# A change to a kernel

A Trainium2 kernel in raw Bass. Each change is traced through the code before it is run; then its result is given, and at the end why.

## The inputs

From the reference program:

~~~python
D_MODEL = 1024
BATCH = 1
SEQ = 256
DEPTH = 2
GRID_W = 64
CTX_LEN = 256
RET_HEADS = 4
RET_DK = 128
RET_DV = 256
RET_CHUNK = 128
RET_GAMMA_EXP0 = 5
NA_HEADS = 8
NA_DH = 64
NA_KH_MAX = 8
NA_KW = 16
FOU_GROUPS = 4
FOU_DG = 128
N_BRANCH = 3
D_FF = 2816
ROPE_BASE = 10000.0
LN_EPS = 1e-6
RET_QK_W = RET_HEADS * RET_DK
RET_V_W = RET_HEADS * RET_DV
NA_W = NA_HEADS * NA_DH
FOU_W = FOU_GROUPS * FOU_DG
SPLIT_SIZES = (RET_QK_W, RET_QK_W, RET_V_W, RET_V_W, NA_W, NA_W, NA_W, FOU_W, N_BRANCH * D_MODEL)
SPLIT_POINTS = tuple(sum(SPLIT_SIZES[:i + 1]) for i in range(len(SPLIT_SIZES) - 1))
D_IN = sum(SPLIT_SIZES)
DEEPNORM_ALPHA = (2 * DEPTH) ** 0.25
DEEPNORM_BETA = (8 * DEPTH) ** -0.25
kernel_name = 'hybrid_retention_natten_fnet_prefix_trunk'
~~~

The reference program's inputs, by name, type and shape:

~~~text
x: float32 [1, 256, 1024]
c: float32 [1, 1024]
ctx: float32 [1, 256, 1024]
c_ctx: float32 [1024]
ada_w: float32 [2, 1024, 9216]
ada_b: float32 [2, 9216]
ln_w: float32 [2, 3, 1024]
ln_b: float32 [2, 3, 1024]
ffa_w1: float32 [2, 1024, 2816]
ffa_w3: float32 [2, 1024, 2816]
ffa_w2: float32 [2, 2816, 1024]
mix_w_in: float32 [2, 1024, 8192]
ret_decay_logit: float32 [2, 2, 4]
ret_gn_w: float32 [2, 1024]
ret_gn_b: float32 [2, 1024]
ret_w_out: float32 [2, 1024, 1024]
na_rpb: float32 [2, 8, 15, 31]
na_w_out: float32 [2, 512, 1024]
fou_w_out: float32 [2, 512, 1024]
mix_w_o: float32 [2, 1024, 1024]
ffb_w1: float32 [2, 1024, 2816]
ffb_w3: float32 [2, 1024, 2816]
ffb_w2: float32 [2, 2816, 1024]
~~~

## The kernel

This version passes the check below. Parts that the changes do not touch are left out, as marked.

~~~python
import itertools
from contextlib import ExitStack
import concourse.bass as bass
from concourse import mybir
F32 = mybir.dt.float32
F32R = mybir.dt.float32r
ALU = mybir.AluOpType
ACT = mybir.ActivationFunctionType
AXX = mybir.AxisListType.X
P = 128
D = 1024
KD = D // P
SEQ = CTX = 256
TOK = SEQ + CTX
NT = TOK // P
LT = SEQ // P
DEPTH = 2
FF = 2816
KF = FF // P
GRID_W = 64
ROWS = SEQ // GRID_W
RH, DK, DV = 4, 128, 256
NH, DH = 8, 64
# ... lines 24 to 29 stand in the diff
C_NQ, C_NK, C_NV, C_FU, C_GT = 3072, 3584, 4096, 4608, 5120
RING = 4
TAIL = RING
UN = 1024
SUBS = 3 * DEPTH
# ... lines 35 to 47 left out
def ret_steps(l):
    first = [(r, 0, SEQ) for r in (*range(KD), *range(12, 16), *range(8, 12))]
# ... lines 50 to 54 left out
        for _ in range(ROPE_AT.count(n)):
# ... lines 56 to 59 left out
    at, u = {}, 0
    def put(name, n):
        nonlocal u
        at[name] = u
# ... lines 64 to 66 left out
        two = 2 if l < DEPTH - 1 else 1
# ... lines 68 to 80 left out
def trunk(nc, io, out):
    AT = plan()
    END = AT["end"]
    ctx = ExitStack()
    with ctx:
        def sem(name):
            return ctx.enter_context(nc.semaphore(name))
        def sb(name, shape, dt=F32, scope=ctx):
            return scope.enter_context(nc.sbuf_tensor(name, shape, dt))
        ps = ctx.enter_context(nc.psum_tensor("ps", [P, 8, 512], F32))
        adaT = sb("adaT", [P, DEPTH, 72])
        modT = sb("modT", [P, 2, 2, KD, 2])
# ... lines 93 to 99 stand in the diff
        lgt = sb("lgt", [P, DEPTH * 2 * RH])
        small = sb("small", [P, 6, DEPTH * 2 * RH])
        meanr = sb("meanr", [P, P], F32R)
        c2 = sb("c2", [P, 2, KD])
        st = sb("st", [P, 2, 2, 12])
        mv = sb("mv", [P, 2, NT, 4])
# ... lines 106 to 124 left out
        with Scope() as s:
# ... lines 126 to 128 left out
            pad = tA[0:NH * RPB_R, 0, 0:DEPTH * TAB].rearrange("p (l c) -> p l c", l=DEPTH)
        with Scope() as s:
            acch = sb("acch", [P, 2, D], F32R, scope=s)
            sb("before_accl", [P, 2, D], scope=s)
            accl = sb("accl", [P, 2, D], F32R, scope=s)
        with Scope() as s:
            rv = sb("rv", [P, NT, RH * DV], scope=s)
            dist = sb("dist", [P, 4, 2, SEQ], scope=s)
        with Scope() as s:
            fu = sb("fu", [P, FG, TOK], scope=s)
# ... lines 139 to 145 stand in the diff
        sb("low", [P, 6, D])
        with Scope() as ffn:
            g = sb("g", [P, KF, TOK], scope=ffn)
            sgf = sb("sgf", [P, 2, TOK], scope=ffn)
            stage_f = (sb("stage_h_f", [P, TAIL, SEQ], F32R, scope=ffn), sb("stage_l_f", [P, TAIL, SEQ], F32R, scope=ffn))
        with Scope() as mix:
            rgz = sb("rgz", [P, KD, TOK], scope=mix)
            with Scope() as s:
# ... lines 154 to 158 left out
                sb("before_dft", [P, 768], scope=s)
                dft_d = sb("dft_d", [P, 2 * P], scope=s)
                dft_n = sb("dft_n", [P, 2, 2, SEQ], scope=s)
            with Scope() as s:
                stage_m = (sb("stage_h_m", [P, KD, SEQ], F32R, scope=s), sb("stage_l_m", [P, KD, SEQ], F32R, scope=s))
                wo_x = sb("wo_x", [P, RING, 2, UN], F32R, scope=s)
# ... lines 165 to 180 stand in the diff
            sem(n) for n in ("c_in", "ident_in", "const_in", "pad_zero", "pad_in", "tab_in", "dist_in", "dft_in", "adab_in")]
        x_in, ctx_in, tables_set, c_turned, c_sig, c_silu = [sem(n) for n in ("x_in", "ctx_in", "tables_set", "c_turned", "c_sig", "c_silu")]
        scale_copied, shift_turned, shift_taken, shift_ctx = [sem(n) for n in ("scale_copied", "shift_turned", "shift_taken", "shift_ctx")]
        lg_abs, lg_exp, lg_ready = sem("lg_abs"), sem("lg_exp"), sem("lg_ready")
        ada_loaded = [sem(f"ada_loaded{i}") for i in range(AR)]
        ada_step, adab_turned, adab_copied, adab_ready = [sem(n) for n in ("ada_step", "adab_turned", "adab_copied", "adab_ready")]
        acc_hi, acc_lo, mean_ready = sem("acc_hi"), sem("acc_lo"), sem("mean_ready")
        gbias_in, first_mm, ada_mm, mod_taken, gate_ready, mods_ready = [sem(n) for n in ("gbias_in", "first_mm", "ada_mm", "mod_taken", "gate_ready", "mods_ready")]
        y_tile, ln_in, post_stat, post_rstd, x_ready = [sem(n) for n in ("y_tile", "ln_in", "post_stat", "post_rstd", "x_ready")]
        pre_stat, pre_rstd, pre_norm, h_turned, h_mod, h_hi, h_lo = [
            sem(n) for n in ("pre_stat", "pre_rstd", "pre_norm", "h_turned", "h_mod", "h_hi", "h_lo")]
        k_hi, k_lo, h_mod_act = sem("k_hi"), sem("k_lo"), sem("h_mod_act")
        y_half, h_mod_vec, slot_free = sem("y_half"), sem("h_mod_vec"), sem("slot_free")
        ff_sig, ff_gate, ff_mul = sem("ff_sig"), sem("ff_gate"), sem("ff_mul")
        stage_hi, stage_lo = sem("stage_hi"), sem("stage_lo")
        in_copied, rv_copied, nv_copied = sem("in_copied"), sem("rv_copied"), sem("nv_copied")
        rg_sig, rg_silu = sem("rg_sig"), sem("rg_silu")
        rope_swapped, rope_done = sem("rope_swapped"), sem("rope_done")
        dec_arg, dec_exp, dec_ready = sem("dec_arg"), sem("dec_exp"), sem("dec_ready")
        rv_tile, nv_tile, r_score, r_prob, r_out, r_sq, r_raw, r_var, r_vare, r_rstd, r_spread, r_taken, r_fin = [
# ... lines 201 to 207 stand in the diff
        g_sig, g_sum = sem("g_sig"), sem("g_sum")
        dve_step, pool_step = sem("dve_step"), sem("pool_step")
        stored = sem("stored")
        def tiles(i):
            return NT if i < SUBS - 2 else LT
# ... lines 213 to 263 left out
        def mid(l):
            return TOK if l < DEPTH - 1 else SEQ
# ... lines 266 to 273 left out
            return sum((KF if j % 3 != 1 else KD) * (2 if both(j) else 1) for j in range(i))
        RET = [len(ret_steps(l)) for l in range(DEPTH)]
# ... lines 276 to 297 stand in the diff
            return [(i, 2)] + ([(i + 1, 0), (i + 1, 1)] if i + 1 < SUBS else [])
        def ada0(i):
# ... lines 300 to 310 left out
        MERGE_ADA = KD + 2
        MERGE_PACE = ((2, 2, 2, 0, 3, 3, 2, 0), (2, 2, 2, 2, 2, 2, 2, 0))
# ... lines 313 to 325 stand in the diff
            def unit(u, src):
                if u >= N_FIRST + RING:
                    sp.wait_ge(w_split, u - RING + 1)
                elif u >= RING:
                    sp.wait_ge(unit_done, u - RING + 1)
                s = u % RING
                k = src.shape[1]
                sp.dma_start(raw[:, s, :].rearrange("p (k n) -> p k n", k=k), src).then_inc(loaded[s], 16)
            def ada_load(i, n):
                s, w = chunks(i)[n // KD]
                kt, m = n % KD, ada0(i) + n
                if m >= AR:
                    sp.wait_ge(ada_step, ada_ops[m - AR + 1])
                sp.dma_start(araw[:, m % AR, :], io["ada_w"][s // 3, kt * P:(kt + 1) * P, bass.ds((s % 3 * 3 + w) * D, D)])\
                  .then_inc(ada_loaded[m % AR], 16)
            def gate_bias(i):
                if i:
                    sp.wait_ge(gate_ready, gate_halves(i))
                c = (i % 3 * 3 + 2) * D
                sp.dma_start(gbias[:], io["ada_b"][i // 3, c:c + D].partition_broadcast(P)).then_inc(gbias_in, 16)
            def rows(w, c0, n, k0=0, k1=KD):
                return w[k0 * P:k1 * P, bass.ds(c0, n)].rearrange("(k p) n -> p k n", p=P)
            sp.dma_start(crow[:, 0], io["c"].rearrange("a (k p) -> (a k) p", p=P)).then_inc(c_in, 16)
            sp.dma_start(crow[:, 1], io["c_ctx"].rearrange("(k p) -> k p", p=P)).then_inc(c_in, 16)
# ... lines 350 to 352 left out
            def ln_params(i):
                if i % 3 == 1:
                    sp.wait_ge(unit_done, AT["wo", i // 3])
                    sp.wait_ge(g_sum, 5 + 40 * (i // 3 + 1))
                elif i >= 1:
                    sp.wait_ge(x_ready, post0(i))
                sp.dma_start(lnw[:], io["ln_w"][i // 3, i % 3].partition_broadcast(P)).then_inc(ln_in, 16)
                sp.dma_start(lnb[:], io["ln_b"][i // 3, i % 3].partition_broadcast(P)).then_inc(ln_in, 16)
            def ffn(i):
# ... lines 362 to 367 left out
                for q, (p, lo, hi) in enumerate(ffn_steps(i)):
# ... lines 369 to 371 left out
                        ada_load(i, n)
                    issued = upto
# ... lines 374 to 380 stand in the diff
                ln_params(i)
                u = AT["w2", i]
# ... lines 383 to 385 left out
            def mixer(l):
# ... lines 387 to 400 left out
                for gi, c0 in enumerate((C_NK, C_NQ)):
                    for j in range(4):
                        unit(u + 4 * gi + j, rows(win, c0 + j * P, P))
                for j in range(4):
                    unit(AT["nv", l] + j, rows(win, C_NV, 512, 2 * j, 2 * j + 2))
                    if j:
# ... lines 407 to 414 stand in the diff
                    c = mm * P
                    v = u + 5 * mm
                    unit(v, rows(win, c + C_GT, P))
                    unit(v + 1, rows(io["ret_w_out"][l], c, P))
                    unit(v + 2, rows(win, c + (C_GT + D), P))
                    unit(v + 3, rows(io["na_fou_w_out"][l], c, P))
# ... lines 421 to 423 left out
                for q in range(KD):
                    unit(AT["wo", l] + q, rows(io["mix_w_o"][l], 0, D, q, q + 1))
                ln_params(i)
            for l in range(DEPTH):
                ffn(3 * l)
# ... lines 429 to 438 stand in the diff
            A = nc.scalar
            def rounded(u):
# ... lines 441 to 445 left out
                A.activation(w_home(u)[0], raw[:, s, :], ACT.Copy).then_inc(w_rounded, 1)
            def normalise(i, t):
# ... lines 448 to 450 left out
                A.activation(tB[:, t % 2], x[:, t], ACT.Identity, scale=mv[:, 1, t, 2:3],
                             bias=mv[:, 1, t, 3:4]).then_inc(pre_norm, 1)
            def modulated(i, t, ks):
# ... lines 454 to 460 left out
                for k in ks:
                    ins = A.activation(tB[:, t % 2, k * P:(k + 1) * P], y[:, k], ACT.Identity, scale=modT[:, i % 2, 1, k, s:s + 1],
                                       bias=modT[:, i % 2, 0, k, s:s + 1])
# ... lines 464 to 473 left out
            def high(i, t):
# ... lines 475 to 547 left out
            def ffn(i):
                u, m = AT["w13", i], ff0(i)
                B, steps = in_banks(i), ffn_steps(i)
                for q, (p, lo, hi) in enumerate(steps):
# ... lines 552 to 559 left out
                    A.activation(sgf[:, j, lo:hi], ps[:, B[2 * j], lo:hi], ACT.Sigmoid).then_inc(ff_sig, 1)
# ... lines 561 to 564 left out
                    if q == GATE_STEP[i + 1 < SUBS] - 1:
                        if i == 0:
                            A.activation(meanr[:], mean256[:], ACT.Copy).then_inc(mean_ready, 1)
                        for st in range(streams(i)):
                            act.wait_ge(ada_step, ada_ops[ada0(i) + KD] - streams(i) + st + 1)
                            A.activation(acch[:, st], acc[:, st], ACT.Copy).then_inc(acc_hi, 1)
                    rounded(v + 5)
                down(i, AT["w2", i], g, KF)
            def tables(q):
                if HEAD <= q < HEAD + 3:
                    dst, name = ((ropeC, "k_rope_c"), (ropeS, "k_rope_s"), (wmask, "k_wmask"))[q - HEAD]
                    act.dma_start(dst[:], io[name]).then_inc(const_in, 16)
                elif HEAD + 4 <= q < HEAD + 4 + DEPTH:
                    l = q - HEAD - 4
                    act.dma_start(gnw[:, l, :], io["ret_gn_w"][l].rearrange("(k p) -> p k", p=P), allow_slow_non_contiguous=True).then_inc(const_in, 16)
                    act.dma_start(gnb[:, l, :], io["ret_gn_b"][l].rearrange("(k p) -> p k", p=P), allow_slow_non_contiguous=True).then_inc(const_in, 16)
                elif q == HEAD + 4 + DEPTH:
# ... lines 582 to 590 stand in the diff
                    A.activation(small[:, 1], small[:, 0], ACT.Exp, scale=-1.0).then_inc(lg_exp, 1)
            def decay(l, h):
                f, b = 2 * l * RH + h, (2 * l + 1) * RH + h
# ... lines 594 to 598 left out
                A.activation(dec[:, h % 2, 2:4], dist[:, 3], ACT.Exp, scale=small[:, 5, b:b + 1]).then_inc(dec_exp, 1)
            def retention(l):
                items, b = r_items[l], r0[l]
                per = len(items) // RH
                for h in range(1, early(l)):
                    decay(l, h)
                for t, (h, s) in enumerate(items):
# ... lines 606 to 610 left out
                    y = ps[:, 4 + t % 2].rearrange("p (a n) -> p a n", a=2)
                    A.activation(rq2[:, t % 2], y, ACT.Square).then_inc(r_sq, 1)
# ... lines 613 to 619 stand in the diff
                        n = key_n(items[v])
                        act.wait_ge(n_turn, b + v + 1)
                        if v >= 2:
                            act.wait_ge(n_out, b + v - 1)
                        o, y = (a.rearrange("p (a c) -> p a c", c=GRID_W) for a in (probT[:, v % 2, 0:n], ps[:, 2 + v % 2, 0:n]))
                        A.copy(o[:, :, ::-1] if items[v][1] == 0 else o, y).then_inc(n_turnc, 1)
                    if t < len(items):
                        n = key_n(items[t])
                        act.wait_ge(n_max, b + t + 1)
# ... lines 629 to 634 left out
                    if t == len(items):
                        act.wait_ge(n_score, b + len(items))
                        A.copy(oh[:, 0:4, 0:N], rgz[:, 0:4, 0:N]).then_inc(o_hi, 1)
                    if t == len(items) + 4:
# ... lines 639 to 648 stand in the diff
                act.wait_ge(in_copied, 4 + in0[l] + n + 1)
                for a in range(4):
                    b = a ^ 1
                    ins = A.copy(to[a * quarter:(a + 1) * quarter], t[b * quarter:(b + 1) * quarter])
                ins.then_inc(rope_swapped, 1)
            def mixer(l):
                i, N = 3 * l + 1, mid(l)
# ... lines 656 to 669 left out
                act.dma_start(dist[:], io["k_dist"]).then_inc(dist_in, 16)
                act.dma_start(dft_d[:], io["k_dft_d"]).then_inc(dft_in, 16)
                act.dma_start(dft_n[:], io["k_dft_n"]).then_inc(dft_in, 16)
                for p in range(4):
# ... lines 674 to 678 left out
                    A.activation(rp[:, p % 2].rearrange("p a n -> p (a n)").rearrange("p (a n) -> p a n", a=2)[:, :, 0:N],
                                 rgz[:, 2 * p:2 * p + 2, 0:N], ACT.Sigmoid).then_inc(rg_sig, 1)
# ... lines 681 to 689 left out
                for t, (gr, s) in enumerate(f_items[l]):
                    act.wait_ge(f_two, f0[l] + t + 1)
                    A.copy(fh[:, gr, s * SEQ:(s + 1) * SEQ], ps[:, 6 + t % 2, 0:SEQ]).then_inc(f_hi, 1)
                u = AT["na_in", l]
                act.wait_ge(r_fin, r0[l] + len(r_items[l]))
                for h in range(4):
                    load_bias(act, l, h)
                for j in range(8):
                    rounded(u + 4 + j)
                    if j >= 4:
# ... lines 700 to 717 stand in the diff
                    act.wait_ge(unit_done, v + 2 * w + 1)
                    act.wait_ge(g_sum, 40 * l + 5 * mm + 2 * w + 1)
                    A.activation(sg[:, w, 0:N], ps[:, (0 if mm else 7, 2, 5)[w], 0:N], ACT.Sigmoid).then_inc(g_sig, 1)
# ... lines 721 to 734 left out
                down(i, AT["wo", l], rgz, KD)
            act.sem_inc(g_sig, 3)
# ... lines 737 to 743 stand in the diff
                act.dma_start(adarow[:, l, :], io["ada_b"][l].rearrange("(r c) -> r c", c=P)).then_inc(adab_in, 16)
            act.wait_ge(pad_zero, 1)
            for l in range(DEPTH):
                act.dma_start(pad[:, l, 48:48 + RPB_C], io["na_rpb"][l].rearrange("h r c -> (h r) c")).then_inc(pad_in, 16)
# ... lines 748 to 757 left out
        def _(pool):
            G = nc.gpsimd
            steps = [0]
            def link(ins):
                steps[0] += 1
                ins.then_inc(pool_step, 1)
                pool.wait_ge(pool_step, steps[0])
# ... lines 765 to 794 left out
            G.memset(pad, 0.0).then_inc(pad_zero, 1)
            G.memset(mean256[:], 1.0 / DV)
            G.memset(nhalf, -0.5).then_inc(tables_set, 1)
            norm(0, False, True)
            for l in range(DEPTH):
                norm(3 * l + 1, True, True)
                for t in range(len(r_items[l])):
                    pool.wait_ge(r_vare, r0[l] + t + 1)
                    G.tensor_tensor(rve[:, t % 4], rve[:, t % 4], nhalf, ALU.pow).then_inc(r_rstd, 1)
# ... lines 804 to 819 stand in the diff
        @block.vector
        def _(dve):
            V = nc.vector
            steps = [0]
            def link(ins):
                steps[0] += 1
                ins.then_inc(dve_step, 1)
                dve.wait_ge(dve_step, steps[0])
            def f(ap):
                return ap.bitcast(F32)
            def split(u):
# ... lines 831 to 834 left out
                high, low = w_home(u)
                V.tensor_tensor(low, raw[:, s, :], f(high), ALU.subtract).then_inc(w_split, 1)
            def ada(i, n):
                s, w = chunks(i)[n // KD]
                kt, m = n % KD, ada0(i) + n
# ... lines 840 to 1162 left out
            def probs(l, t):
                items, b = r_items[l], r0[l]
                per = len(items) // RH
# ... lines 1166 to 1177 left out
            def retention(l):
                items, b = r_items[l], r0[l]
                per = len(items) // RH
# ... lines 1181 to 1183 left out
                def finish(t):
# ... lines 1185 to 1198 left out
                    ins.then_inc(r_fin, 1)
                for t in range(len(items) + 3):
# ... lines 1201 to 1207 left out
                        variance(t - 1)
                    if t % per == 0 and t < TAIL * per:
# ... lines 1210 to 1229 stand in the diff
                    dve.wait_ge(o_hi, 3 * l + max(p // 2, 1))
                    V.tensor_tensor(ol[:, p:p + n, 0:N], rgz[:, p:p + n, 0:N], f(oh[:, p:p + n, 0:N]), ALU.subtract).then_inc(o_lo, 1)
                for t in range(len(items) + 5):
# ... lines 1233 to 1237 left out
                        low(0, 4)
                    if t == len(items) + 4:
# ... lines 1240 to 1249 stand in the diff
                dve.wait_ge(unit_done, u + 1)
                V.tensor_copy(dst, ps[:, idx % 4, 0:dst.shape[-1]]).then_inc(in_copied, 1)
            def mixer(l):
                i, N = 3 * l + 1, mid(l)
                u = AT["ret_in", l]
                B = in_banks(i)
                for slot in ret_slots(l):
# ... lines 1257 to 1259 left out
                    _, n, r, lo, hi = slot
                    bank = B[n % 4]
# ... lines 1262 to 1377 left out
        def _(pe):
            T = nc.tensor
# ... lines 1380 to 1414 left out
            def first(u):
# ... lines 1416 to 1466 left out
            def project(l):
                i, u, (sh_, sl_) = 3 * l + 1, AT["wo", l], stage_m
                pe.wait_ge(g_sum, 5 + 40 * l + 5 * (KD - 1) + 1)
                for t in range(tiles(i)):
                    c, first, last = t % LT * P, t % LT == 0, t == tiles(i) - 1
# ... lines 1472 to 1546 left out
            def ffn(i):
                u, m = AT["w13", i], ff0(i)
                B, src = in_banks(i), (hh, hl)
# ... lines 1550 to 1584 left out
            def token_form(u, n, width_, tile_done, order, banks_free, between={}):
                kt_per = UN // width_
                def product(k, t):
                    s = (u + k) % RING
                    for kk in range(kt_per):
                        kt = k * kt_per + kk
# ... lines 1591 to 1626 left out
            def retention(l):
                items, b = r_items[l], r0[l]
                def values(t):
# ... lines 1630 to 1633 left out
                    kts = list(range(NT) if s == 0 else range(LT, NT))
# ... lines 1635 to 1659 left out
                pe.wait_ge(rv_copied, NT * l + 2)
                ret_scores(l, 1)
                pe.wait_ge(rv_copied, NT * l + 3)
# ... lines 1663 to 1673 left out
                form_a(AT["fu", l], 0, (hh, hl), mid(l))
                spread(last - 1)
                variance(last)
                pe.wait_ge(in_copied, in0[l] + 1 + RET[l] + 1)
                form_a(AT["fu", l] + 1, 1, (hh, hl), mid(l))
# ... lines 1679 to 1692 stand in the diff
                        pe.wait_ge(n_turnc, b + t - 1)
                    for j in range(key_n(items[t]) // P):
                        w = slice(j * P, (j + 1) * P)
# ... lines 1696 to 1714 stand in the diff
                    if 3 <= t < len(items) + 3:
                        turned(t - 3)
                    if t == len(items):
                        form_a(AT["merge", l], 7, (hh, hl), mid(l))
                    if t >= 4:
                        values(t - 4)
            def mixer(l):
                i, N, src = 3 * l + 1, mid(l), (hh, hl)
# ... lines 1723 to 1728 left out
                B = in_banks(i)
# ... lines 1730 to 1755 left out
                for t in range(len(f_items[l]) + 1):
# ... lines 1757 to 1770 left out
                    if t >= 1:
# ... lines 1772 to 1779 left out
                        ins.then_inc(f_two, 1)
# ... lines 1781 to 1784 left out
                pe.wait_ge(f_lo, f0[l] + len(f_items[l]))
                token_form(AT["nv", l], 4, 512, nv_tile, range(NT), nv_banks,
                           {1 + st: lambda st=st: ada_gates(i, st, (6 - 2 * st, 7 - 2 * st)) for st in range(streams(i))})
                pe.wait_ge(nv_copied, NT * (l + 1))
# ... lines 1789 to 1791 left out
                for mm in range(KD):
# ... lines 1793 to 1797 left out
                    form_a(v + 1, 1, (oh, ol), N, src_at={0: (o_lo, 3 * l + 1), 4: (o_lo, 3 * l + 2), 6: (o_lo, 3 * l + 3)} if mm == 0 else {})
                    pe.wait_ge(g_sig, sgn + 2)
                    form_a(v + 2, 2, src, N)
                    if mm == 3:
# ... lines 1802 to 1808 stand in the diff
                    form_a(v + 4, 5, src, N)
                    if mm == 3 and htiles(i + 1) == NT:
# ... lines 1811 to 1814 left out
            for a in range(2):
                T.transpose(ps[:, 5, a * KD:(a + 1) * KD], crow[:, a], ident[0:KD, 0:KD]).then_inc(c_turned, 1)
            pe.wait_ge(c_silu, 1)
            for u in range(N_FIRST):
                first(u)
                if u == RING - 1:
                    pe.wait_ge(adab_in, 16 * DEPTH)
                    for l in range(DEPTH):
                        T.transpose(ps[:, 6, l * 72:(l + 1) * 72], adarow[:, l, :], ident[0:72, 0:72]).then_inc(adab_turned, 1)
# ... lines 1824 to 1839 left out
                ffn(3 * l + 2)
def constants():
    import numpy as np
# ... lines 1843 to 1849 stand in the diff
        ang = p.astype(f32)[None, :] * freq[:, None]
        for a in range(2):
            rows = slice(half * 2 * q + a * q, half * 2 * q + (a + 1) * q)
            C[rows], S[rows] = np.cos(ang), np.sin(ang)
        S[half * 2 * q:half * 2 * q + q] *= -1
    k["k_rope_c"], k["k_rope_s"] = C, S
# ... lines 1856 to 1873 stand in the diff
_INS = ['x', 'c', 'ctx', 'c_ctx', 'ada_w', 'ada_b', 'ln_w', 'ln_b', 'ffa_w1', 'ffa_w3', 'ffa_w2', 'mix_w_in',
        'ret_decay_logit', 'ret_gn_w', 'ret_gn_b', 'ret_w_out', 'na_rpb', 'mix_w_o',
        'ffb_w1', 'ffb_w3', 'ffb_w2']
def kernel(**inputs):
    import numpy as np
# ... lines 1879 to 1881 left out
    arrays, io = {}, {}
    both = [("na_fou_w_out", np.concatenate([inputs["na_w_out"], inputs["fou_w_out"]], axis=1))]
    for name, a in [(n, inputs[n]) for n in _INS] + both + list(constants().items()):
        a = np.ascontiguousarray(a)
        arrays[f"in_{name}"] = a
        io[name] = nc.dram_tensor(f"in_{name}", a.shape, mybir.dt.from_np(a.dtype), kind="ExternalInput").ap()
# ... lines 1888 to 1891 left out
~~~

## The check

Each version is built for the chip and then run in the instruction-level simulator with its race detector on. The run must end, and the outputs must be finite and agree with the reference within bounds. A version can fail by a data race, a semaphore race, a deadlock, NaN or inf, wrong values, a read of memory that it has not written, or a refusal by the build. The simulator fills memory that was never written with NaN and refuses most reads of bytes that still belong to an earlier tile. The race detector takes semaphore waits and drains, with what follows from them, as order. Queue order serves between TensorE's matmuls and transposes, except in the row-tile case below; on another engine it does not order a compute instruction's write after an earlier compute instruction's read, whatever the distance. It also counts as data races, when nothing orders them, two engines on one PSUM bank and 32-partition quadrant, reads included; two matmuls from different row tiles of one tiling mode into one bank and quadrant; and two Pool instructions in which different Q7 cores both read or both write the same 16 partitions, the cores being counted from each operand's start partition. A wait on an engine's compute instruction covers its earlier compute instructions. Most reads of SBUF or PSUM bytes last written under another tensor's name are refused, padding included.

## Change 1, to the kernel above

~~~diff
--- before.py
+++ after.py
@@ -24,6 +24,10 @@
 FG = 4
 RPB_R, RPB_C = 15, 31
 TAB = 128
+QC, WC = 16, 32
+NQ = GRID_W // QC
+WIN = tuple(min(max(QC * j - 8, 0), GRID_W - WC) for j in range(NQ))
+LOCAL = WC * ROWS
 EPS = 1e-6
 ALPHA = float((2 * DEPTH) ** 0.25)
 C_RQ, C_RK, C_RV, C_RG = 0, 512, 1024, 2048
@@ -93,7 +97,7 @@
         ident = sb("ident", [P, P])
         ropeC = sb("ropeC", [P, SEQ])
         ropeS = sb("ropeS", [P, SEQ])
-        wmask = sb("wmask", [P, GRID_W])
+        wmask = sb("wmask", [P, NQ * WC])
         mean256 = sb("mean256", [P, P])
         gnw = sb("gnw", [P, DEPTH, KD])
         gnb = sb("gnb", [P, DEPTH, KD])
@@ -139,7 +143,7 @@
             fA = sb("fA", [P, 2, 2, 2 * P], scope=s)
         with Scope() as s:
             nk = sb("nk", [P, 4, TOK], scope=s)
-            nv = sb("nv", [P, NT, NH, P], scope=s)
+            nv = sb("nv", [P, NQ + LT, 4 * P], scope=s)
         with Scope() as s:
             oh = sb("oh", [P, KD, TOK], F32R, scope=s)
             sg = sb("sg", [P, 3, TOK], scope=s)
@@ -165,16 +169,16 @@
             fh = sb("fh", [P, FG, TOK], F32R, scope=mix)
             fl = sb("fl", [P, FG, TOK], F32R, scope=mix)
             with Scope() as s:
-                nq = sb("nq", [P, NH, TOK], scope=s)
+                nq = sb("nq", [P, 2, NH // 2, NQ, P], scope=s)
             ah = sb("ah", [P, FG, TOK], F32R, scope=mix)
             al = sb("al", [P, FG, TOK], F32R, scope=mix)
             with Scope() as s:
-                bias = sb("bias", [P, 4, LT, SEQ], scope=s)
+                bias = sb("bias", [P, 4, ROWS, NQ * WC], scope=s)
                 prob = sb("prob", [P, 4, TOK], scope=s)
                 probT = sb("probT", [P, 2, TOK], scope=s)
             with Scope() as s:
                 ol = sb("ol", [P, KD, TOK], F32R, scope=s)
-        tab = nc.dram_tensor("rpb_table", [DEPTH, NH, RPB_R, TAB], F32).ap()
+        tab = nc.dram_tensor("rpb_table", [DEPTH, NH * RPB_R, QC, NQ * WC], F32).ap()
         loaded = [sem(f"loaded{i}") for i in range(RING)]
         w_rounded, w_split, unit_done = sem("w_rounded"), sem("w_split"), sem("unit_done")
         c_in, ident_in, const_in, pad_zero, pad_in, tab_in, dist_in, dft_in, adab_in = [
@@ -201,7 +205,7 @@
             sem(n) for n in ("rv_tile", "nv_tile", "r_score", "r_prob", "r_out", "r_sq", "r_raw", "r_var", "r_vare", "r_rstd", "r_spread", "r_taken", "r_fin")]
         f_one, f_onec, f_two, f_hi, f_lo = [sem(n) for n in ("f_one", "f_onec", "f_two", "f_hi", "f_lo")]
         bias_in = [sem(f"bias_in{i}") for i in range(4)]
-        bias_masked, nq_zero, nv_zero, nq_copied = [sem(n) for n in ("bias_masked", "nq_zero", "nv_zero", "nq_copied")]
+        bias_masked, nq_zero, nv_window, nq_copied = [sem(n) for n in ("bias_masked", "nq_zero", "nv_window", "nq_copied")]
         n_score, n_max, n_exp, n_norm, n_turn, n_turnc, n_out, n_hi, n_lo = [
             sem(n) for n in ("n_score", "n_max", "n_exp", "n_norm", "n_turn", "n_turnc", "n_out", "n_hi", "n_lo")]
         o_hi, o_lo = sem("o_hi"), sem("o_lo")
@@ -276,22 +280,31 @@
         in0 = [0, RET[0] + 8]
         X_UNITS = 16
         r_items = [[(h, s) for h in range(RH) for s in range(2 if l < DEPTH - 1 else 1)] for l in range(DEPTH)]
-        n_items = [[(2 * pr + a, s, q) for pr in range(NH // 2) for s in range(2 if l < DEPTH - 1 else 1) for q in range(LT) for a in range(2)]
-                   for l in range(DEPTH)]
+        n_items = [[(pr, s, j) for pr in range(NH // 2) for s in range(2 if l < DEPTH - 1 else 1) for j in range(NQ)] for l in range(DEPTH)]
         f_items = [[(gr, s) for gr in range(FG) for s in range(2 if l < DEPTH - 1 else 1)] for l in range(DEPTH)]
         r0 = [0, len(r_items[0])]
         n0 = [0, len(n_items[0])]
+        g0 = [0, len(n_items[0]) // NQ]
+        groups = [len(items) // NQ for items in n_items]
         f0 = [0, len(f_items[0])]
         N_CONST = 8
         SCORE_BANKS = (0, 1, 6)
-        def q_slot(h):
-            return 4 * (h % 2) + h // 2
         def streams(i):
             return 2 if tiles(i) == NT else 1
         def early(l):
             return 2 // (len(r_items[l]) // RH)
+        NV_PARTS = [(j, src, max(ROWS * (WIN[j] - w), 0), min(ROWS * (WIN[j] + WC - w), P), max(ROWS * (w - WIN[j]), 0))
+                    for j in range(1, NQ - 1) for src, w in ((0, WIN[0]), (NQ - 1, WIN[-1]))]
+        def out_blocks(y, outs, item, a):
+            pr, s, _ = item
+            p = slice(DH * a, DH * a + DH)
+            if s:
+                y = y[p].rearrange("p (j b q) -> p b j q", b=2, q=DH)[:, a]
+                return y, [o[p, pr, SEQ:TOK].rearrange("p (j q) -> p j q", q=DH) for o in outs]
+            y = y[p].rearrange("p (j b r c) -> p b j r c", b=2, r=ROWS, c=QC)[:, a]
+            return y, [o[p, pr, 0:SEQ].rearrange("p (j c r) -> p j r c", r=ROWS, c=QC) for o in outs]
         def key_n(item):
-            return TOK if item[1] == 0 else CTX
+            return LOCAL + CTX if item[1] == 0 else CTX
         def chunks(i):
             if i < 0:
                 return [(0, 0)]
@@ -313,13 +326,16 @@
         MERGE_LOADS = ((0, 2, 2, 2, 2, 3, 2, 1), (0, 2, 2, 2, 2, 2, 2, 2))
         ada_ops = list(itertools.accumulate((chunk_streams(s, w) for i in range(-1, SUBS) for s, w in chunks(i) for _ in range(KD)),
                                             initial=0))
+        def by_column(tokens, t):
+            n = P // ROWS
+            return tokens[0].rearrange("(r c) d -> c r d", r=ROWS)[t * n:(t + 1) * n]
+        def pad_window(l, j):
+            v = pad[:, l, 48 + WIN[j] - QC * j:48 + WIN[j] - QC * j + WC]
+            return bass.AP(v.tensor, offset=v.offset, ap=[v.ap[0], [1, QC], [1, WC]])
         def load_bias(queue, l, h):
-            for r in range(ROWS):
-                row = (l * NH + h) * RPB_R + 7 - r
-                src = bass.AP(tab.tensor, offset=row * TAB, ap=[[1, GRID_W], [TAB, ROWS], [1, GRID_W]])
-                part = (r % 2) * GRID_W
-                queue.dma_start(bias[part:part + GRID_W, h % 4, r // 2, :].rearrange("p (r c) -> p r c", r=ROWS), src)\
-                     .then_inc(bias_in[h % 4], 16)
+            row = (l * NH + h) * RPB_R + RPB_R // 2 - (ROWS - 1)
+            src = bass.AP(tab.tensor, offset=row * QC * NQ * WC, ap=[[NQ * WC, ROWS * QC], [QC * NQ * WC, ROWS], [1, NQ * WC]])
+            queue.dma_start(bias[DH * (h % 2):DH * (h % 2) + DH, h // 2], src).then_inc(bias_in[h // 2], 16)
         block = ctx.enter_context(nc.Block())
         @block.sync
         def _(sp):
@@ -374,7 +390,7 @@
                     unit(u + 2 * q + 1, rows(w3, p * P, P))
                     if i == 0 and q == 2:
                         for t in range(LT):
-                            sp.dma_start(x[:, LT + t, :], io["ctx"][0, t * P:(t + 1) * P, :]).then_inc(ctx_in, 16)
+                            sp.dma_start(x[:, LT + t, :], by_column(io["ctx"], t)).then_inc(ctx_in, 16)
                     if q == 4:
                         gate_bias(i)
                 assert issued == n_ada
@@ -407,8 +423,9 @@
                         ada_load(i, AR + j - 1)
                 for n in range(AR + 3, MERGE_ADA):
                     ada_load(i, n)
+                sp.wait_ge(r_fin, r0[l] + len(r_items[l]))
+                sp.wait_ge(tab_in, 16 * DEPTH * NQ)
                 for h in range(4, NH):
-                    sp.wait_ge(n_max, n0[l] + len(n_items[l]) // 4 * (h // 2 - 2) + 3 + h % 2)
                     load_bias(sp, l, h)
                 u = AT["merge", l]
                 for mm in range(KD):
@@ -429,10 +446,10 @@
                 mixer(l)
                 ffn(3 * l + 2)
             sp.wait_ge(x_ready, post0(SUBS - 1) + 1)
-            sp.dma_start(out[0, 0:P, :], x[:, 0, :]).then_inc(stored, 16)
+            sp.dma_start(by_column(out, 0), x[:, 0, :]).then_inc(stored, 16)
             for h in range(2):
                 sp.wait_ge(x_ready, post0(SUBS - 1) + 2 + h)
-                sp.dma_start(out[0, P:2 * P, h * 512:(h + 1) * 512], x[:, 1, h * 512:(h + 1) * 512]).then_inc(stored, 16)
+                sp.dma_start(by_column(out, 1)[:, :, h * 512:(h + 1) * 512], x[:, 1, h * 512:(h + 1) * 512]).then_inc(stored, 16)
             sp.wait_ge(stored, 16 * 3)
         @block.scalar
         def _(act):
@@ -582,9 +599,10 @@
                     act.dma_start(lgt[:], io["ret_decay_logit"].rearrange("l d h -> (l d h)").partition_broadcast(P)).then_inc(const_in, 16)
                     act.wait_ge(pad_in, 16 * DEPTH)
                     for l in range(DEPTH):
-                        act.dma_start(tab[l].rearrange("h r c -> (h r) c"), pad[:, l, :]).then_inc(tab_in, 16)
+                        for j in range(NQ):
+                            act.dma_start(tab[l, :, :, j * WC:(j + 1) * WC], pad_window(l, j)).then_inc(tab_in, 16)
                 elif q == HEAD + 7 + DEPTH:
-                    act.wait_ge(tab_in, 16 * DEPTH)
+                    act.wait_ge(tab_in, 16 * DEPTH * NQ)
                     act.wait_ge(const_in, 16 * N_CONST)
                     A.activation(small[:, 0], lgt[:], ACT.Abs).then_inc(lg_abs, 1)
                     act.wait_ge(lg_abs, 1)
@@ -613,7 +631,6 @@
                     A.copy(kq[:, h::4, s * SEQ:(s + 1) * SEQ], y).then_inc(r_raw, 1)
             def attention(l, N):
                 items, b = n_items[l], n0[l]
-                per = len(items) // NH
                 for t in range(len(items) + 5):
                     if 3 <= t < len(items) + 3:
                         v = t - 3
@@ -639,10 +656,13 @@
                         act.wait_ge(n_out, b + len(items))
                         for p in (4, 6):
                             A.copy(oh[:, p:p + 2, 0:N], rgz[:, p:p + 2, 0:N]).then_inc(o_hi, 1)
-                    if t >= 5 and (t - 4) % (2 * per) == 0:
-                        pr = (t - 4) // (2 * per) - 1
-                        act.wait_ge(n_out, b + 2 * per * (pr + 1))
-                        A.copy(ah[:, pr, 0:N], ps[:, 4 + pr % 2, 0:N]).then_inc(n_hi, 1)
+                    if t >= 5 and (t - 4) % NQ == 0:
+                        grp = (t - 4) // NQ - 1
+                        act.wait_ge(n_out, b + NQ * (grp + 1))
+                        for a in range(2):
+                            y, o = out_blocks(ps[:, 4 + grp % 2], (ah,), items[NQ * grp], a)
+                            ins = A.copy(o[0], y)
+                        ins.then_inc(n_hi, 1)
             def rope_swap(l, j):
                 n, quarter = KD + j, DK // 4
                 t, to = kq[:, ret_steps(l)[n][0] - KD, 0:SEQ], rp[:, j % 2, j // 2]
@@ -700,18 +720,20 @@
                         act.wait_ge(unit_done, u + j + 1)
                         for a in range(2):
                             p0 = DH * a
-                            o, y = (w[p0:p0 + DH].rearrange("p (r c) -> p r c", c=GRID_W) for w in (nq[:, 4 * a + j - 4, 0:N], ps[:, j - 4, 0:N]))
-                            ins = A.activation(o[:, 0:ROWS, ::-1], y[:, 0:ROWS], ACT.Copy, scale=DH ** -0.5)
+                            o, y = nq[p0:p0 + DH, :, j - 4, :, DH * a:DH * a + DH], ps[p0:p0 + DH, j - 4]
+                            ins = A.activation(o[:, 0].rearrange("p j (r c) -> p j c r", r=ROWS)[:, :, ::-1, ::-1],
+                                               y[:, 0:SEQ].rearrange("p (j c r) -> p j c r", c=QC, r=ROWS), ACT.Copy, scale=DH ** -0.5)
                             if N > SEQ:
-                                ins = A.activation(o[:, ROWS:], y[:, ROWS:], ACT.Copy, scale=DH ** -0.5)
+                                ins = A.activation(o[:, 1], y[:, SEQ:N].rearrange("p (j q) -> p j q", q=DH), ACT.Copy, scale=DH ** -0.5)
                         ins.then_inc(nq_copied, 1)
                 u = AT["nv", l]
                 for t in range(NT):
                     act.wait_ge(*((nv_tile, (NT - 1) * l + t + 1) if t < NT - 1 else (unit_done, u + 4)))
-                    for a in range(2):
-                        ins = A.copy(nv[:, t, a::2, DH * a:DH * a + DH],
-                                     ps[:, t].rearrange("p (h n) -> p h n", h=NH)[:, a::2])
-                    ins.then_inc(nv_copied, 1)
+                    A.copy(nv[:, (0, NQ - 1, NQ, NQ + 1)[t]], ps[:, t]).then_inc(nv_copied, 1)
+                    if t == 1:
+                        act.wait_ge(nv_copied, NT * l + 2)
+                        for j, src, p0, p1, q0 in NV_PARTS:
+                            act.dma_start(nv[q0:q0 + p1 - p0, j], nv[p0:p1, src]).then_inc(nv_window, 16)
                 attention(l, N)
                 u = AT["merge", l]
                 def gate(v, mm, w):
@@ -737,7 +759,7 @@
             act.sem_inc(w_rounded, N_FIRST)
             act.dma_start(ident[:], io["k_ident"]).then_inc(ident_in, 16)
             for t in range(LT):
-                act.dma_start(x[:, t, :], io["x"][0, t * P:(t + 1) * P, :]).then_inc(x_in, 16)
+                act.dma_start(x[:, t, :], by_column(io["x"], t)).then_inc(x_in, 16)
             act.wait_ge(c_turned, 2)
             A.activation(c2s, ps[:, 5, 0:2 * KD].rearrange("p (a k) -> p a k", a=2), ACT.Sigmoid).then_inc(c_sig, 1)
             for l in range(DEPTH):
@@ -804,16 +826,11 @@
                 pool.wait_ge(r_fin, r0[l] + len(r_items[l]))
                 for a in range(2):
                     p0 = DH - DH * a
-                    G.memset(nq[p0:p0 + DH, 4 * a:4 * a + 4, 0:mid(l)], 0.0).then_inc(nq_zero, 1)
+                    G.memset(nq[p0:p0 + DH, 0:mid(l) // SEQ, :, :, DH * a:DH * a + DH].rearrange("p s h j q -> p (s h j) q"), 0.0).then_inc(nq_zero, 1)
                 pool.wait_ge(nq_zero, 2 * l + 2)
-                pool.wait_ge(f_two, f0[l] + len(f_items[l]))
-                for a in range(2):
-                    ins = G.memset(nv[:, :, a::2, DH - DH * a:P - DH * a], 0.0)
-                ins.then_inc(nv_zero, 1)
-                for h in range(NH):
-                    pool.wait_ge(bias_in[h % 4], 16 * ROWS * (l * NH // 4 + h // 4 + 1))
-                    b = bias[:, h % 4].rearrange("p q (r c) -> p (q r) c", c=GRID_W)
-                    G.tensor_tensor(b, b, wmask[:].unsqueeze(1).broadcast_to([P, LT * ROWS, GRID_W]), ALU.add)\
+                for pr in range(NH // 2):
+                    pool.wait_ge(bias_in[pr], 32 * (l + 1))
+                    G.tensor_tensor(bias[:, pr], bias[:, pr], wmask[:].unsqueeze(1).broadcast_to([P, ROWS, NQ * WC]), ALU.add)\
                      .then_inc(bias_masked, 1)
                 norm(3 * l + 2, True, True)
                 norm(3 * l + 3, True, 3 * l + 3 < SUBS)
@@ -1210,20 +1227,20 @@
                         split(AT["rv", l] + KD + t // per)
             def attention(l, N):
                 items, b = n_items[l], n0[l]
-                per = len(items) // NH
                 def invert(t):
                     dve.wait_ge(n_exp, b + t + 1)
                     link(V.reciprocal(nmax[:, t % 3, 3:4], nmax[:, t % 3, 2:3]))
                     w = prob[:, t % 4, 0:key_n(items[t])]
                     V.tensor_scalar(w, w, nmax[:, t % 3, 3:4], None, ALU.mult).then_inc(n_norm, 1)
                 def maximum(t):
-                    h, s, q = items[t]
+                    pr, s, j = items[t]
                     y = ps[:, SCORE_BANKS[t % 3]]
                     dve.wait_ge(n_score, b + t + 1)
                     if s == 0:
-                        if q == 0:
-                            dve.wait_ge(bias_masked, NH * l + h + 1)
-                        link(V.tensor_tensor(y[:, 0:SEQ], y[:, 0:SEQ], bias[:, h % 4, q], ALU.add))
+                        if j == 0:
+                            dve.wait_ge(bias_masked, NH // 2 * l + pr + 1)
+                        w = y[:, 0:LOCAL].rearrange("p (c r) -> p r c", r=ROWS)
+                        link(V.tensor_tensor(w, w, bias[:, pr, :, j * WC:(j + 1) * WC], ALU.add))
                     link(V.tensor_reduce(nmax[:, t % 3, 0:1], y[:, 0:key_n(items[t])], AXX, ALU.max))
                     V.tensor_scalar(nmax[:, t % 3, 1:2], nmax[:, t % 3, 0:1], -1.0, None, ALU.mult).then_inc(n_max, 1)
                 def low(p, n):
@@ -1240,10 +1257,13 @@
                         dve.wait_ge(n_out, b + len(items))
                         low(4, 2)
                         low(6, 2)
-                    if t >= 5 and (t - 4) % (2 * per) == 0:
-                        pr = (t - 4) // (2 * per) - 1
-                        dve.wait_ge(n_hi, 4 * l + pr + 1)
-                        V.tensor_tensor(al[:, pr, 0:N], ps[:, 4 + pr % 2, 0:N], f(ah[:, pr, 0:N]), ALU.subtract).then_inc(n_lo, 1)
+                    if t >= 5 and (t - 4) % NQ == 0:
+                        grp = (t - 4) // NQ - 1
+                        dve.wait_ge(n_hi, g0[l] + grp + 1)
+                        for a in range(2):
+                            y, (high, low_) = out_blocks(ps[:, 4 + grp % 2], (ah, al), items[NQ * grp], a)
+                            ins = V.tensor_tensor(low_, y, f(high), ALU.subtract)
+                        ins.then_inc(n_lo, 1)
                     if 0 <= t - (len(items) - RING) < RING:
                         split(AT["merge", l] + t - (len(items) - RING))
             def copy_in(dst, u, idx):
@@ -1679,14 +1699,17 @@
                 spread(last)
             def attention(l):
                 items, b = n_items[l], n0[l]
-                per = len(items) // NH
                 def scores(t):
-                    h, s, q = items[t]
+                    pr, s, j = items[t]
                     if t >= 3:
                         pe.wait_ge(n_exp, b + t - 2)
-                    c = s * SEQ + q * P
-                    T.matmul(ps[:, SCORE_BANKS[t % 3], 0:key_n(items[t])], nq[:, q_slot(h), c:c + P],
-                             nk[:, h // 2, s * SEQ:TOK], start=True, stop=True).then_inc(n_score, 1)
+                    bank = ps[:, SCORE_BANKS[t % 3]]
+                    if s == 0:
+                        q = nq[:, 0, pr, j]
+                        T.matmul(bank[:, 0:LOCAL], q, nk[:, pr, ROWS * WIN[j]:ROWS * WIN[j] + LOCAL], start=True, stop=True)
+                        T.matmul(bank[:, LOCAL:LOCAL + CTX], q, nk[:, pr, SEQ:TOK], start=True, stop=True).then_inc(n_score, 1)
+                    else:
+                        T.matmul(bank[:, 0:CTX], nq[:, 1, pr, j], nk[:, pr, SEQ:TOK], start=True, stop=True).then_inc(n_score, 1)
                 def turned(t):
                     pe.wait_ge(n_norm, b + t + 1)
                     if t >= 2:
@@ -1696,19 +1719,19 @@
                         ins = T.transpose(ps[:, 2 + t % 2, w], prob[:, t % 4, w], ident[:])
                     ins.then_inc(n_turn, 1)
                 def values(t):
-                    h, s, q = items[t]
-                    pr = h // 2
+                    pr, s, j = items[t]
+                    grp = t // NQ
                     pe.wait_ge(n_turnc, b + t + 1)
-                    if t % (2 * per) == 0 and pr >= 2:
-                        pe.wait_ge(n_lo, 4 * l + pr - 1)
-                    c = s * SEQ + q * P
-                    kts = list(range(NT) if s == 0 else range(LT, NT))
-                    for j, kt in enumerate(kts):
-                        ins = T.matmul(ps[:, 4 + pr % 2, c:c + P], nv[:, kt, h], probT[:, t % 2, j * P:(j + 1) * P],
-                                       start=j == 0 and h % 2 == 0, stop=j == len(kts) - 1 and h % 2 == 1)
+                    if j == 0 and grp >= 2:
+                        pe.wait_ge(n_lo, g0[l] + grp - 1)
+                    if s == 0 and 0 < j < NQ - 1:
+                        pe.wait_ge(nv_window, 16 * len(NV_PARTS) * (l + 1))
+                    kts = ([j] if s == 0 else []) + [NQ, NQ + 1]
+                    for m, kt in enumerate(kts):
+                        ins = T.matmul(ps[:, 4 + grp % 2, j * P:(j + 1) * P], nv[:, kt, pr * P:(pr + 1) * P], probT[:, t % 2, m * P:(m + 1) * P],
+                                       start=m == 0, stop=m == len(kts) - 1)
                     ins.then_inc(n_out, 1)
                 pe.wait_ge(nq_zero, 2 * l + 2)
-                pe.wait_ge(nv_zero, l + 1)
                 for t in range(len(items) + 4):
                     if t < len(items):
                         scores(t)
@@ -1802,7 +1825,7 @@
                         mixer_turn(i, 0, 0)
                     pe.wait_ge(g_sum, smn + 4)
                     if mm == 0:
-                        pe.wait_ge(n_lo, 4 * (l + 1))
+                        pe.wait_ge(n_lo, g0[l] + groups[l])
                     form_a(v + 3, 3, (ah, al), N, kts=4, last=False)
                     form_a(v + 3, 4, (fh, fl), N, kts=4, row=4)
                     pe.wait_ge(g_sig, sgn + 3)
@@ -1843,7 +1866,7 @@
     f32 = np.float32
     k = {"k_ident": np.eye(P, dtype=f32)}
     C, S = np.zeros((P, SEQ), f32), np.zeros((P, SEQ), f32)
-    pos = np.arange(SEQ)
+    pos = np.arange(SEQ) % ROWS * GRID_W + np.arange(SEQ) // ROWS
     q = DK // 4
     freq = (f32(10000.0) ** (-np.arange(q, dtype=f32) / f32(q))).astype(f32)
     for half, p in enumerate((pos // GRID_W, pos % GRID_W)):
@@ -1856,18 +1879,19 @@
     d = np.arange(P)
     ang = 2 * np.pi * (np.outer(d, d) % P) / P
     k["k_dft_d"] = np.concatenate([np.cos(ang), np.sin(ang)], 1).astype(f32)
-    n = np.arange(SEQ)
+    n = pos
     ang = 2 * np.pi * (np.outer(n, n) % SEQ) / SEQ
     s = 1 / np.sqrt(SEQ * P)
     both = np.stack([np.cos(ang) * s, -np.sin(ang) * s], 1).astype(f32)
     k["k_dft_n"] = np.ascontiguousarray(both.reshape(2, P, 2, SEQ).transpose(1, 0, 2, 3))
-    cq = GRID_W - 1 - np.arange(P) % GRID_W
-    start = np.clip(cq - 8, 0, GRID_W - 16)
-    ck = np.arange(GRID_W)
-    inside = (ck[None] >= start[:, None]) & (ck[None] < start[:, None] + 16)
-    k["k_wmask"] = np.where(inside, 0, -1e30).astype(f32)
-    key = (np.arange(2)[None, :, None] * P + np.arange(P)[:, None, None]).astype(f32)
-    qry = np.arange(SEQ, dtype=f32)[None, None, :]
+    tile = np.arange(NQ)
+    cq = QC * tile[None] + QC - 1 - (np.arange(P) % QC)[:, None]
+    first = np.clip(cq - 8, 0, GRID_W - 16)[:, :, None]
+    ck = (np.array(WIN)[:, None] + np.arange(WC)[None])[None]
+    inside = (ck >= first) & (ck < first + 16)
+    k["k_wmask"] = np.where(inside, 0, -1e30).astype(f32).reshape(P, NQ * WC)
+    key = pos.reshape(2, P).T[:, :, None].astype(f32)
+    qry = pos.astype(f32)[None, None, :]
     k["k_dist"] = np.ascontiguousarray(np.stack([np.maximum(qry - key, 0), np.maximum(key - qry, 0),
                                                  qry + CTX - key, SEQ - qry + key], 1).astype(f32))
     return k
~~~

### Trace

1. The diff in its order.
 - Constants: QC=16, WC=32, NQ=4, WIN=(0,8,24,32), LOCAL=128.
 - `wmask`: 64 to 128 floats.
 - `nv`: [P,6,512], was 4096 floats, now 3072. `nq`: [P,2,4,4,128], still 4096. `bias`: [P,4,4,128], still 2048.
 - `tab`: [2,120,16,128] in DRAM.
 - `nv_zero` gives way to `nv_window`.
 - `n_items` become (pair, stream, column tile). `g0`, `groups`, `NV_PARTS`, `out_blocks` are new; `key_n` gives 384 or 256.
 - `by_column`, `pad_window`, `load_bias`: DMA patterns.
 - SP: input and output order, new waits before heads 4 to 7.
 - ACT: table DMAs, output copies, `nq` and `nv` copies, window DMAs.
 - Pool: zeroing and masking. DVE: bias add and low parts. PE: scores and values.
 - Constants follow `pos`.

2. Is the token order consistent? `by_column` places token n at column n//4, row n%4. `pos = n%4*64 + n//4` gives that original index. RoPE takes `pos//64` and `pos%64`. The DFT takes pos on both axes, so input and output are both permuted. `key = pos.reshape(2,P).T` gives [P,2], matching tile and partition. The context is permuted by the same function and uses the same distance and DFT tables. Output is written back through `by_column`. The order agrees.

3. Are those DMAs legal? SBUF `x[:, t, :]` is [128,1024] and DRAM is [32,4,1024]. Element counts and traversal agree: partition 4c+r meets row r*64+c. The SBUF side keeps its partitions in dim 0, as the Trainium skill on DMA requires. The outermost sizes 128 and 32 share the divisor 16. Other printed DMAs match ranks explicitly, so a builder check on rank remains a risk. No printed line shows one.

4. Does the query layout match mask and bias? The ACT copy views a head's 64 columns as (r c), permutes to c r, and reverses both. So local q=r'*16+c' has r=3-r', c=15-c'. The mask's `QC*tile + QC - 1 - P%QC` uses the same c'. For j=1 the starts run 8..23 and the ends reach 38, inside 8..39. For j=3 columns 40..63 lie inside 32..63.

5. Bias values: the base row is h*15+4. Source partition step 128 over 64 entries crosses a table row after each 16, adding r'. With key row kr the row is 4+r'+kr = 7+kr-r. The table column is WIN-16j+c'+cc, equal to key minus query plus 15. Pad indices run from 32 to 94, inside 128, and the pad is zeroed before the loads. The destination [64,4,128] equals the source shape.

6. Table semaphores: ACT issues 8 DMAs, total 128, and waits `16*DEPTH*NQ`=128; SP does too. Any further `tab_in` wait would be in lines left out. `bias_in[pr]` receives two DMAs per layer; Pool waits 32, then 64, always the full count. Masking increments four per layer; DVE waits 4l+pr+1.

7. May SP load heads 4 to 7 that early over the overlaid area? ACT loads the others after its `f_two` waits, but SP names only `r_fin`. Before this SP issues nv unit 3, whose `unit` waits `w_split` through all na_in units. The last four of those splits follow ACT's `rounded(u + 4 + j)`, printed after the `f_two` loop. Thus Fourier reads are ordered before SP as well.

8. Scores: tile (pr,0,j) multiplies block-diagonal `nq` by 128 window keys at 4*WIN[j], then by 256 context keys. Both matmuls start in one bank on disjoint columns. By the Trainium skill on PSUM, the second start clears bits, not data, and neither result needs later accumulation. The semaphore on the second covers the first. Zeroing a=0 covers partitions 64..127, columns 0..63; a=1 covers the opposite block. ACT fills the others.

9. Does `ah`/`al` overwrite live queries? By the scopes, `nq` closes and `ah`, `al` take its 4096 floats. `ah[:,pr]` lies on nq[0,pr] and `al[:,pr]` on nq[1,pr]. Group 0 is (0, stream 0), and its `al` write hits context queries used by items 4..7. ACT waits `n_out` 4 first. PE iteration 7 runs `scores(7)` before `values(3)`, so that count proves items 4..7 were scored; DVE follows through `n_hi`. The same margin holds at group 2: `n_out` 12 follows scores 15. In the last layer stream 1 is unused.

10. Turned probabilities: `ACT` reverses each run of 64, so 63-q becomes r*16+c. `out_blocks` reads (j b r c), picks b=a, and writes (j c r) in r c order. Context uses (j b q) unreversed. Partition halves match head halves. Three free dims fit the three-3-D-pattern tensor_tensor, and only one input is in PSUM.

11. Values: copies put x tiles in slots 0 and 3, context in 4 and 5. NV_PARTS gives slot 1: 32..127 of slot 0 to 0..95, 0..31 of slot 3 to 96..127. Slot 2: 96..127 to 0..31, 0..95 to 32..127. Every row is filled. ACT waits `nv_copied` 4l+2 before those DMAs, and PE waits 64*(l+1), the full four DMAs. Each column group starts once and finishes before the next start, so bit clearing harms no open sum. The removed zeros are unnecessary, as cross-head blocks are never read.

12. Could the loops deadlock? Group g's copy comes at t=4g+8. PE's first `n_lo` wait is at t=12 for group 2, needing group 0, done by ACT and DVE at t=8. The last copy at t=36 needs `n_out` 32, issued by PE at t=35. Layer 1 uses g0=8; its final `n_lo` is 12, and 8+4 increments occur. `oh` over `nk` waits all scores; over `nv`, all outputs, which include `nv_window`.

13. Space: only `wmask` grows, by 256 bytes per partition; the total cannot be formed from printed lines.

14. Nothing traced fails. The riskiest new access is the `al` write over still-needed queries, closed by `act.wait_ge(n_out, b + NQ * (grp + 1))` with PE's scores-before-values order. The forecast is a pass, with remaining doubt about the unequal-rank DMAs, hidden space and an unseen `tab_in` wait.

Verdict before the run: it passes the check (chance of passing: 80 in 100).

### Result

The version passed the check. It also gave the right result on a Trainium2 chip.

## Why change 1 passed

A near version failed with a data race:

~~~text
RaceCondition: Serialization hazard (Pool instruction with Q7 core 0 writing SBUF partitions 64-79 then Pool instruction with Q7 core 4 writing SBUF partitions 64-79): the earlier instruction is Pool instruction #54 and engine Pool is only synchronized with Pool instructions through #53 when the current instruction issues; two Q7 cores both reading, or both writing, the same 16 SBUF partitions at the same time can corrupt data and hang the Pool engine (seen on trn2 hardware). Make the Pool engine wait for the earlier instruction's completion before it issues the current one.
Earlier instruction:
[cut]
~~~

From that version to this one (the hunks that bear on the fault; 3 others are left out):

~~~diff
--- before.py
+++ after.py
@@ -827,5 +827,6 @@
                 for a in range(2):
                     p0 = DH - DH * a
-                    G.memset(nq[p0:p0 + DH, :, 0:mid(l) // DH, DH * a:DH * a + DH], 0.0).then_inc(nq_zero, 1)
+                    G.memset(nq[p0:p0 + DH, 0:mid(l) // SEQ, :, :, DH * a:DH * a + DH].rearrange("p s h j q -> p (s h j) q"), 0.0).then_inc(nq_zero, 1)
+                pool.wait_ge(nq_zero, 2 * l + 2)
                 for pr in range(NH // 2):
                     pool.wait_ge(bias_in[pr], 32 * (l + 1))
~~~

The easiest break is on Pool. `G.memset(nq[p0:p0 + DH, ...` with a=0 starts at partition 64, so core 0 writes 64-79. `G.tensor_tensor(bias[:, pr], ...` starts at 0 over 128 partitions, so core 4 writes 64-79. The rule, from the message and the core count given in the check, is that Pool must wait for the earlier instruction. `pool.wait_ge(nq_zero, 2 * l + 2)` does this: 2 in layer 0, 4 in layer 1. That line already stood in the starting kernel, and the change keeps it.

The near version lacks it. Its only wait before the add is on `bias_in`, which DMAs raise. The message's #54 is likely the a=0 memset. The a=1 memset covers 0-63, so it cannot be the partner; the likely partner is the first mask add.

The near layout may have carried a second hazard, which its reported run does not show. Its memset suggests the shape `[P, NH // 2, 2 * NQ, P]`; the declaration is not printed. If `ah`, `al` and the waits were as in this version, `al[:, 0]` falls on pair 2's first four tiles, stream 0, items 16 to 19. Group 0's low part, on items 16 and 17, is written after `n_out` 4, which by itself proves only items through 7 scored. With `[P, 2, NH // 2, NQ, P]` that write falls on pair 0's stream 1, items 4 and 5, which are already scored.

The trace in hindsight. The forecast was right. Step 9 decided the layout risk, and its semaphore counts hold: `n_out` 4 follows scores 7, `n_out` 12 follows scores 15. It overstates the reach of group 0's `al` write, which fills 256 columns and so covers the queries of items 4 and 5 only; those of items 6 and 7 fall to group 1. Step 8 followed the zeroed blocks but left Pool's order against the mask add untested, so the reason for the pass is incomplete.

Step 7 is false in "SP names only `r_fin`": the new lines also wait for `tab_in` at 128. Its ordering through nv unit 3 rests on unit positions set in left-out lines.

The table, window, group and `n_lo` counts recompute as stated. The pass settles the doubts about DMA ranks, hidden space and a left-out `tab_in` wait.

To carry over. When a Pool instruction that starts at partition 64 precedes one over all 128 partitions, look for a Pool wait on the first one's completion, even if they write different tensors. When queries are laid out under later output tiles, map each output write to the item whose query it covers and count whether that item is already scored.
